# A change to a kernel

A Trainium2 kernel in raw Bass. Each change is traced through the code before it is run; then its result is given, and at the end why.

## The inputs

From the reference program:

~~~python
D_MODEL = 2048
BATCH = 1
SEQ = 256
DEPTH = 2
CHUNK = 64
N_A = DEPTH // 2
N_B = DEPTH - N_A
CONV_WIDTH = 31
SB_HEADS = 16
SB_HEAD_DIM = D_MODEL // SB_HEADS
Q_BLOCK = 128
PEER_HEADS = 8
N_KEYS = 128
N_EXPERTS = N_KEYS * N_KEYS
PEER_TOPK = 16
D_QUERY = 256
D_QHALF = D_QUERY // 2
TOKEN_BLOCK = 128
ALPHA = (2.0 * DEPTH) ** 0.25
DEEPNORM_BETA = (8.0 * DEPTH) ** -0.25
LN_EPS = 1e-5
kernel_name = "yoco_conformer_stickbreaking_peer"
_drawn_inputs = setup_inputs
def setup_inputs(seed: int = 0) -> dict:
    key = jax.random.key(seed)
    ks = jax.random.split(key, 20)
    D = D_MODEL
    f32 = jnp.float32
    nrm = lambda k, shape, scale: jax.random.normal(k, shape, f32) * scale
    return {
        "x": jax.random.normal(ks[0], (BATCH, SEQ, D), f32),
        "conv_w_in": nrm(ks[1], (N_A, D, 2 * D), D ** -0.5),
        "conv_b_in": nrm(ks[2], (N_A, 2 * D), 0.02),
        "conv_w_dw": nrm(ks[3], (N_A, CONV_WIDTH, 1, D), CONV_WIDTH ** -0.5),
        "conv_b_dw": nrm(ks[4], (N_A, D), 0.02),
        "conv_ln_g": 1.0 + nrm(ks[5], (N_A, D), 0.02),
        "conv_ln_b": nrm(ks[6], (N_A, D), 0.02),
        "conv_w_out": nrm(ks[7], (N_A, D, D), D ** -0.5 * DEEPNORM_BETA),
        "conv_b_out": nrm(ks[8], (N_A, D), 0.02),
        "attn_w_kv": jnp.concatenate([
            nrm(ks[9], (D, D), D ** -0.5),
            nrm(ks[10], (D, D), D ** -0.5 * DEEPNORM_BETA)], axis=1),
        "attn_w_q": nrm(ks[11], (N_B, D, D), D ** -0.5),
        "attn_w_o": nrm(ks[12], (N_B, D, D), D ** -0.5 * DEEPNORM_BETA),
        "peer_w_q": nrm(ks[13], (DEPTH, D, PEER_HEADS * D_QUERY), D ** -0.5),
        "peer_sub_keys": nrm(ks[14], (DEPTH, PEER_HEADS, 2, N_KEYS, D_QHALF), D_QHALF ** -0.5),
        "peer_u": nrm(ks[15], (DEPTH, N_EXPERTS, D), D ** -0.5),
        "peer_v": nrm(ks[16], (DEPTH, N_EXPERTS, D), DEEPNORM_BETA),
        "ln_g": 1.0 + nrm(ks[17], (DEPTH, 2, D), 0.02),
        "ln_b": nrm(ks[18], (DEPTH, 2, D), 0.02),
    }
def setup_inputs(seed=0):
    import zlib
    import numpy as np
    out = dict(_drawn_inputs(seed))
    spreads = {}
    factors = {}
    for name, (base, spread) in spreads.items():
        noise = np.random.default_rng([zlib.crc32(name.encode()), seed]).standard_normal(out[name].shape)
        drawn = base * np.exp(spread * noise) if base else spread * noise
        out[name] = __import__('jax').numpy.asarray(drawn.astype(out[name].dtype))
    for name, factor in factors.items():
        out[name] = (out[name] * factor).astype(out[name].dtype)
    return out
~~~

## The kernel

This version passes the check below. Parts that the changes do not touch are left out, as marked.

~~~python
from contextlib import ExitStack
import concourse.bass as bass
from concourse import mybir
F32 = mybir.dt.float32
F32R = mybir.dt.float32r
U32 = mybir.dt.uint32
ALU = mybir.AluOpType
ACT = mybir.ActivationFunctionType
AX_X = mybir.AxisListType.X
P = 128
LN_EPS = 1e-5
TOPK = 16
RING = 4
U_RING = 8
TURNED = (1, 5)
G_RING = 6
D_RING = 4
BATCH = 4
# ... lines 19 to 24 stand in the diff
LN_HEAD = 9
HEAD_STEPS = 31
PART_LOGITS = 1
# ... lines 28 to 36 left out
def build(nc, x, conv_w_in, conv_b_in, conv_w_dw, conv_b_dw, conv_ln_g, conv_ln_b, conv_w_out, conv_b_out,
          attn_w_kv, attn_w_q, attn_w_o, peer_w_q, peer_sub_keys, peer_u, peer_v, ln_g, ln_b, out):
    _, S, D = x.shape
    KC = D // P
    TB = S // P
# ... lines 42 to 44 left out
    LAYERS, PH, _, NKEY, DQ = peer_sub_keys.shape
    HC = PH * 2
    NEXP = peer_u.shape[1]
    SLOTS = PH * TOPK
    GROUPS = SLOTS // U_RING
    DOTTED = [s for s in range(U_RING) if s not in TURNED]
    NT, ND = len(TURNED), len(DOTTED)
    HALF = D // 2
# ... lines 53 to 58 stand in the diff
        return HEAD_STEPS * h + (PART_STEPS if h >= EARLY_HEADS else 0)
    def part_at(tb, half):
        n = 2 * tb + half
        return HEAD_STEPS * (PH if n else EARLY_HEADS) + PART_STEPS * n
    Q = D // 512
    PANELS = 8
    assert TB == 2 and KC == 16 and Q == 4 and NKEY == P and DQ == P and HC == KC
    P_OUT, P_WQ = 2 * PANELS, [3 * PANELS, 8 * PANELS]
    P_K, P_V, P_Q, P_O = 4 * PANELS, 5 * PANELS, 6 * PANELS, 7 * PANELS
# ... lines 68 to 72 left out
    U_K, U_V, U_Q, U_O = first_half(P_K), first_half(P_V), first_half(P_Q), first_half(P_O)
    TOKEN_MAJOR = (range(U_OUT, U_OUT + HALVES), range(U_V, U_V + HALVES), range(U_O, U_O + HALVES))
    with ExitStack() as ctx:
        def sb(name, shape, dt=F32):
            return ctx.enter_context(nc.sbuf_tensor(name, shape, dt))
        def sem(name):
            return ctx.enter_context(nc.semaphore(name))
        ps = ctx.enter_context(nc.psum_tensor("ps", [P, 8, 512], F32))
# ... lines 81 to 88 left out
        work = sb("work", [P, 20480])
# ... lines 90 to 99 left out
        stats = sb("stats", [P, TB, Q, 6])
        mv = sb("mv", [P, TB, 2])
        lnv = sb("lnv", [P, TB, 3])
        index = sb("index", [P, TB, SLOTS], U32)
        index_v = sb("index_v", [P, TB, SLOTS], U32)
# ... lines 105 to 107 left out
        coef = sb("coef", [P, TB, SLOTS])
# ... lines 109 to 172 left out
        hot = view(16384, SLOTS, TOPK)
# ... lines 174 to 185 left out
        u_row = [sem(f"u_row{i}") for i in range(U_RING)]
        g_row = [sem(f"g_row{i}") for i in range(G_RING)]
        v_all = [sem(f"v_all{i}") for i in range(D_RING)]
# ... lines 189 to 195 left out
        w_rounded, w_split = sem("w_rounded"), sem("w_split")
# ... lines 197 to 207 left out
        ln_steps = [sem(f"ln_steps{i}") for i in range(4)]
# ... lines 209 to 214 left out
        index_copied, pool_tick = sem("index_copied"), sem("pool_tick")
        u_used = sem("u_used")
        dot_x_turned, dot_x_taken = sem("dot_x_turned"), sem("dot_x_taken")
# ... lines 218 to 223 stand in the diff
        set_made, set_weighed, set_weighed_pool = sem("set_made"), sem("set_weighed"), sem("set_weighed_pool")
        set_used = sem("set_used")
        numbers_ready, numbers_taken = sem("numbers_ready"), sem("numbers_taken")
# ... lines 227 to 234 left out
        v_tab = peer_v.rearrange("l e (c d) -> (l e c) d", c=2)
        def panel_chan(slot):
            return ring[:, slot, :].rearrange("p (c n) -> p c n", c=KC)
        def panel_tok(slot):
            return ring[:, slot, :].rearrange("p (c n) -> p c n", c=2)
# ... lines 240 to 243 left out
        def raw_half(u):
            slot, m = (u // 2) % 2, u % 2
            if any(u in r for r in TOKEN_MAJOR):
                return panel_tok(slot)[:, m, :]
            return panel_chan(slot)[:, :, m * P:(m + 1) * P]
# ... lines 249 to 255 left out
        def turned_banks(h):
            return ps[:, Q + 2 * h:Q + 2 * h + 2, :].rearrange("p a (b c) -> p (a b) c", c=P)
        def add_tile(k):
# ... lines 259 to 264 stand in the diff
            return (Q + 2) * tb
        def mix_bank(tb, b):
            return 2 * tb + b
        def add_sum(tb):
            return ps[:, Q * tb:Q * tb + Q // 2, :].rearrange("p a b -> p (a b)")
# ... lines 270 to 278 left out
        def _(sp):
            for tb in range(TB):
                sp.dma_start(x_tok[:, tb, :], x[0, tb * P:(tb + 1) * P, :]).then_inc(x_loaded, 16)
            def by_columns(w):
                return w.rearrange("(c p) n -> p c n", p=P)
            def load_chan(w, n, col):
# ... lines 285 to 291 stand in the diff
            def load_keys(layer):
                sp.dma_start(sk_raw, peer_sub_keys[layer].rearrange("h c k d -> k (h c) d")).then_inc(sk_loaded, 16)
            sp.dma_start(vec_raw[0:NB_IN, :], conv_b_in.rearrange("l (r p) -> (l r) p", p=P)).then_inc(vec_loaded, 16)
            for i, w in enumerate((conv_b_dw, conv_ln_g, conv_ln_b)):
                at = NB_IN + i * KC
                sp.dma_start(vec_raw[at:at + KC, :], w.rearrange("l (r p) -> (l r) p", p=P)).then_inc(vec_loaded, 16)
            taps_by_row = conv_w_dw.rearrange("l w o (c p) -> (l w o c) p", p=P)
            RT = W * KC // 4
            sp.dma_start(taps_raw[0:RT, :, :], taps_by_row.rearrange("(r q) p -> q r p", q=RT)).then_inc(vec_loaded, 16)
# ... lines 301 to 303 left out
            sp.dma_start(bias_row[0:1, :], conv_b_out).then_inc(bias_loaded, 16)
            load_keys(0)
            with sp.Fori(1, 2 * PANELS // RING) as i:
                for s in range(RING):
                    sp.wait_ge(proj, 2 * RING * i + (2 * s - 2 * RING + (2 if s % 2 else 3)))
                    sp.dma_start(panel_chan(s), by_columns(w_in)[:, :, bass.ds(i * 512 + ((s % 2) * D + (s // 2) * 256), 256)]) \
                      .then_inc(panel[s], 16)
            def load_split(w, n, p, token_major=False, col=0):
                local = n - P_OUT
                if local < 2:
                    sp.wait_ge(proj, IN_HALVES - 5 + local)
                elif n >= P_K + 2 or n < P_K:
                    sp.wait_ge(w_split, 2 * (local - 1))
# ... lines 317 to 320 left out
                sp.dma_start(to, src).then_inc(panel[local % 2], 16)
            for p in range(PANELS):
                load_split(conv_w_out[0], P_OUT + p, p, True)
                if p == 1:
                    sp.wait_ge(pe_conv, 1)
                    load_rows(0)
            for p in range(PANELS):
                load_split(peer_w_q[0], P_WQ[0] + p, p)
# ... lines 329 to 335 stand in the diff
                        sp.dma_start(all_v[:, k, :], rows[bass.ds(i * (D_RING * P) + k * P, P), HALF:D]).then_inc(v_all[k], 16)
                sp.wait_ge(mix_taken, 2 + BATCHES * TB * (layer + 1))
                for k in range(D_RING):
                    row = full * D_RING + k
                    if k == 2:
                        sp.wait_ge(d_used, D_RING + layer * NKEY + full * D_RING)
                        load_rows(2 * layer + 1)
                    if k >= 2:
                        sp.wait_ge(d_used, D_RING + layer * NKEY + row - 1)
                    sp.dma_start(last_v[:, k % 2, :], rows[row * P:(row + 1) * P, HALF:D]).then_inc(v_last[k % 2], 16)
            load_v(0)
            sp.wait_ge(d_used, D_RING + NKEY)
# ... lines 348 to 354 left out
            for p in range(PANELS):
                load_split(attn_w_o[0], P_O + p, p, True)
                if p == 2:
                    sp.wait_ge(o_split, HEADS)
                    load_keys(1)
            for p in range(PANELS):
                load_split(peer_w_q[1], P_WQ[1] + p, p)
# ... lines 362 to 368 stand in the diff
        @block.gpsimd
        def _(pool):
            pool.memset(ones[:, :], 1.0).then_inc(consts, 1)
# ... lines 372 to 385 left out
            pool.sem_inc(pool_free, 1)
# ... lines 387 to 389 left out
            def convolve(first, last):
                with pool.Fori(first, last) as i:
                    pool.wait_ge(glu_done, i * 4 + 5)
                    pool.sem_inc(pool_tick, 1)
                    pool.wait_ge(pool_fed, i * 2 + 2)
                    pool.sem_inc(pool_tick, 1)
                    pool.wait_ge(pool_steps, i * STEPS + STEPS)
                    pool.sem_inc(pool_tick, 1)
                    pool.tensor_scalar(pool_sum, pool_pad[:, 0:S], pool_tap[:, 0:1], pool_tap[:, W:W + 1],
                                       ALU.mult, ALU.add).then_inc(pool_steps, 1)
                    product(1).then_inc(pool_steps, 1)
                    for w in range(1, W):
# ... lines 402 to 404 left out
                        pool.tensor_tensor(out=pool_sum, in0=pool_sum, in1=pool_prod[:, w % 3, :], op=ALU.add).then_inc(pool_steps, 1)
                    pool.wait_ge(pool_steps, i * STEPS + 2 * STEPS)
                    pool.sem_inc(pool_tick, 1)
                    chunk = conv[:, bass.ds(i * 4, 1), :].rearrange("p a b -> p (a b)")
# ... lines 409 to 415 left out
            def split_half(u):
                pool.wait_ge(w_rounded, u + 1)
                pool.wait_ge(proj, buffer_free(u))
                whole = u in TOKEN_MAJOR[0]
                for q in range(Q):
                    part = slice(q * 512, (q + 1) * 512) if whole else (slice(None), slice(q * Q, (q + 1) * Q))
                    last = pool.tensor_tensor(out=half_as(w_lo, u)[:, part] if whole else half_as(w_lo, u)[:, part[1], :],
                                              in0=raw_half(u)[:, part] if whole else raw_half(u)[:, part[1], :],
                                              in1=(half_as(w_hi, u)[:, part] if whole else half_as(w_hi, u)[:, part[1], :]).bitcast(F32),
                                              op=ALU.subtract)
                last.then_inc(w_split, 1)
            for u in range(2):
                split_half(U_OUT + u)
            for layer in range(LAYERS):
                pool.wait_ge(w_split, U_WQ[layer])
                def copy_numbers(half, tb, slots, copies):
                    pool.tensor_copy(index_now[:, half, :], index[:, tb, slots]).then_inc(index_copied, 1)
                    pool.wait_ge(index_copied, copies)
                    pool.sem_inc(pool_tick, 1)
                def gather_tile(half, s, turns, uses):
                    if s in TURNED:
                        pool.wait_ge(u_turned, turns + (2 * TURNED.index(s) + 2))
                    else:
                        pool.wait_ge(u_used, uses + (DOTTED.index(s) + 1))
                    pool.sem_inc(pool_tick, 1)
                    pool.indirect_dma_start(
                        u_tile(s), None, u_tab,
# ... lines 443 to 449 stand in the diff
                    else:
                        copy_numbers(half, tb, bass.ds(i * (2 * U_RING) + first, U_RING), i * 2 + copies)
                    for s in range(U_RING):
                        gather_tile(half, s, n * (2 * NT) if i is None else i * (4 * NT) + n * (2 * NT),
                                    n * ND if i is None else i * (2 * ND) + n * ND)
                opening = layer * TB * GROUPS
                for u in range(HALVES):
                    split_half(U_WQ[layer] + u)
# ... lines 458 to 464 stand in the diff
                for s in range(2, RING):
                    gather_tile(0, s, opening * 2 * NT, opening * ND)
                pool.wait_ge(proj, 2 * (P_WQ[layer] + PANELS))
                for s in range(RING, U_RING):
                    gather_tile(0, s, opening * 2 * NT, opening * ND)
                gather_group(0, 1, 1)
                with pool.Fori(0, GROUPS // 4 - 1) as i:
                    for half in range(2):
                        gather_group(0, 2 + half, half, i)
                for tb, part in ((0, 1), (1, 0), (1, 1)):
                    pool.wait_ge(route[layer], part_at(tb, part) + PART_INDEX)
                    with pool.Fori(0, GROUPS // 4) as i:
                        for half in range(2):
# ... lines 478 to 484 stand in the diff
                        add_tile(n % G_RING), None, v_tab,
                        bass.IndirectOffsetOnAxis(ap=index_v[:, n % TB, n // TB:n // TB + 1], axis=0)).then_inc(g_row[n % G_RING], 16)
                for n in range(G_RING):
                    if n == 2:
                        pool.wait_ge(h_steps, 2 + 2 * NT * GROUPS * TB * (layer + 1))
                    gather_add(n)
                pool.wait_ge(slot_taken, layer * TB + 2)
                for r in range(ROUNDS):
# ... lines 493 to 498 left out
                    if r < FIRST_ADDS:
                        gather_add(G_RING + r)
                for n in range(G_RING + FIRST_ADDS, OPEN_GATHERS):
                    gather_add(n)
                def gather_adds(half, first_slot, count, copies, n):
                    pool.tensor_copy(index_add[:, half, :, 0:count], index_v[:, :, first_slot]).then_inc(index_copied, 1)
                    pool.wait_ge(index_copied, copies)
                    pool.sem_inc(pool_tick, 1)
                    for k in range(TB * count):
                        pool.wait_ge(g_used, n + k)
                        pool.sem_inc(pool_tick, 1)
# ... lines 510 to 521 stand in the diff
            pe.sem_inc(u_turned, 2 * NT)
            pe.sem_inc(h_steps, 2)
            pe.sem_inc(set_used, SETS)
            def turn_x(n):
                for tb in range(TB):
                    if n == 0 and tb == 0:
# ... lines 528 to 534 stand in the diff
                        mm.then_inc(xt_ready, 1)
            def passes(k, u, hi, lo, cols, x_cols):
                for w, xx in ((w_hi, hi), (w_hi, lo), (w_lo, hi)):
                    yield half_as(w, u)[:, k, cols] if cols is not None else half_as(w, u), xx[:, k, x_cols]
            def multiply_chan(u, j):
                for k in range(KC):
                    for t, (w, xx) in enumerate(passes(k, u, x_hi, x_lo, slice(0, P), slice(0, S))):
                        mm = pe.matmul(ps[:, j, 0:S], w, xx, start=(k == 0 and t == 0), stop=(k == KC - 1 and t == 2))
                mm.then_inc(proj, 1)
            def split_chan(u0, taken0):
                with pe.Fori(0, HALVES // 8) as i:
                    for j in range(8):
                        pe.wait_ge(w_split, i * 8 + (u0 + j + 1))
                        pe.wait_ge(chunk_taken, i * 8 + (taken0 + j + 1))
                        multiply_chan(u0 + j, j)
            def split_tok(u0, hi, lo, ready, add):
                def multiply(k, tb):
                    for q in range(Q):
                        if k == KC - 1 and q:
                            mm.then_inc(bank_sum, 1)
                        for t, (w, xx) in enumerate(passes(k, u0 + k, hi, lo, None, slice(tb * P, (tb + 1) * P))):
                            mm = pe.matmul(ps[:, Q * tb + q, :], xx, w[:, q * 512:(q + 1) * 512],
                                           start=(not add and k == 0 and t == 0), stop=(k == KC - 1 and t == 2),
                                           skip_group_check=True)
                    return mm
                for k in range(KC):
                    pe.wait_ge(w_split, u0 + k + 1)
# ... lines 562 to 568 left out
            def residual(tb, q):
                return pe.matmul(ps[:, Q * tb + q, :], alpha_ident[:, :], x_tok[:, tb, q * 512:(q + 1) * 512],
# ... lines 571 to 614 left out
            for n, k in enumerate(CONV_ORDER):
                if n == EARLY_SUMS:
                    pe.wait_ge(glu_done, 4 + KC)
                    pe.wait_ge(bias_loaded, 16)
                    for b in range(6):
                        if b >= Q:
                            wait_shifted(pe, PE_CHUNKS[b - Q])
# ... lines 622 to 634 left out
            def peer(layer):
# ... lines 636 to 644 left out
                with pe.Fori(0, PANELS // RING) as i:
                    for s in range(RING):
                        for m in range(2):
                            j = 2 * s + m
                            pe.wait_ge(w_split, i * 8 + (U_WQ[layer] + j + 1))
# ... lines 650 to 666 left out
                def turn_coef(tb):
                    pe.wait_ge(numbers_taken, (layer + 1) * TB)
                    pe.wait_ge(coef_done, layer * TB + tb + 1)
                    pe.transpose(ps[:, coef_bank(tb), 0:P], coef[:, tb, :], ident[:, :]).then_inc(slot_ready, 1)
# ... lines 671 to 746 left out
                for i in range(full):
                    for k in range(D_RING):
                        pe.wait_ge(v_all[k], (layer * full + i + 1) * 16)
                        weigh(i * D_RING + k, all_v[:, k, :]).then_inc(d_used, 1)
                for k in range(D_RING):
                    pe.wait_ge(v_last[k % 2], (2 * layer + k // 2 + 1) * 16)
                    mm = weigh(full * D_RING + k, last_v[:, k % 2, :]).then_inc(d_used, 1)
# ... lines 754 to 760 left out
            for t in range(-2, HEADS + 3):
                if t + 2 < HEADS:
                    h = t + 2
                    pe.wait_ge(w_split, U_Q + h + 1)
# ... lines 765 to 798 left out
            for b in range(6):
                if b == 4:
                    pe.wait_ge(o_split, HEADS)
                residual(b // Q, b % Q)
# ... lines 803 to 805 left out
        def _(act):
            act.sem_inc(chunk_taken, 8)
            act.sem_inc(mix_taken, 2)
            act.sem_inc(u_taken, 2)
            act.sem_inc(score_taken, 8)
            def take_x(n):
                for b in range(8):
                    tb, j = b // Q, b % Q
                    act.wait_ge(xt_ready, 8 * n + b + 1)
                    to = x_hi if n else x_chan
                    act.activation(to[:, 4 * j:4 * j + 4, tb * P:(tb + 1) * P],
                                   ps[:, b, :].rearrange("p (a b) -> p a b", a=4), ACT.Copy).then_inc(xt_taken, 1)
            def norm(n, tb):
# ... lines 819 to 825 stand in the diff
                    n = P_OUT + u // 2
                    act.wait_ge(panel[n % 2], 16 * landed(n))
                act.wait_ge(proj, buffer_free(u))
                act.activation(half_as(w_hi, u), raw_half(u), ACT.Copy).then_inc(w_rounded, 1)
            def exp_of(layer, tb, half):
                act.wait_ge(route[layer], part_at(tb, half) + PART_LOGITS)
                part = logits[:, half * (PH // 2):(half + 1) * (PH // 2), :]
# ... lines 833 to 846 left out
            with act.Fori(0, KC // 4) as i:
                for b in range(4):
                    act.wait_ge(proj, i * 8 + (2 * b + 2))
                    act.sem_inc(act_tick, 1)
                    act.wait_ge(glu_done, i * 4 + (b + 3))
                    act.sem_inc(act_tick, 1)
                    act.activation(sig[:, b % 2, :], ps[:, b, S:2 * S], ACT.Sigmoid,
                                   bias=vec[:, bass.ds(i * 4 + (KC + b), 1)]).then_inc(sig_ready, 1)
# ... lines 855 to 859 left out
            for k in CONV_ORDER[KC // 2:]:
                if k == CONV_ORDER[-1]:
                    act.wait_ge(pe_conv, 2)
                    for u in range(2):
                        round_half(U_OUT + u)
# ... lines 865 to 882 left out
            def peer(layer):
# ... lines 884 to 911 left out
                def gelu_of(tb):
                    n = layer * TB + tb
                    act.wait_ge(u_used, ND * (1 + (n + 1) * GROUPS))
                    act.wait_ge(h_taken, NT * (1 + (n + 1) * GROUPS))
                    act.activation(coef[:, tb, :], coef[:, tb, :], ACT.Gelu).then_inc(gelu_done, 1)
# ... lines 917 to 936 left out
                def take_turned(tb, i):
                    for e in range(NT):
                        n = (layer * TB + tb) * GROUPS * NT + e
                        for h in range(2):
                            act.wait_ge(u_turned, i * (2 * NT) + (2 * NT + 2 * n + h + 1))
                            act.sem_inc(act_tick, 1)
                            act.wait_ge(h_steps, i * (2 * NT) + (2 * n + h + 1))
                            act.sem_inc(act_tick, 1)
# ... lines 945 to 955 left out
                with act.Fori(12, GROUPS) as i:
# ... lines 957 to 973 left out
                with act.Fori(0, DOUBLE) as i:
# ... lines 975 to 977 left out
                with act.Fori(2 * DOUBLE, GROUPS) as i:
# ... lines 979 to 983 left out
                def weigh_set(i, m):
                    act.wait_ge(set_made, i * SETS + (layer * ROUNDS * SETS + m + 1))
                    for k in range(PAIR):
                        last = act.activation(hot_set[:, m, 0, k, :], hot_set[:, m, 0, k, :], ACT.Copy,
                                              scale=by_slot[:, 1, 2, bass.ds(i * (SETS * PAIR) + (m * PAIR + k), 1)])
# ... lines 989 to 995 left out
                with act.Fori(0, 1) as i:
                    weigh_round(i, True)
                with act.Fori(1, ROUNDS) as i:
# ... lines 999 to 1009 stand in the diff
                c = u - 2
                if c < U_V:
                    act.wait_ge(proj, IN_HALVES + c + 1)
                    act.activation(k_t[:, c - U_K, :], ps[:, c % 8, 0:S], ACT.Copy).then_inc(chunk_taken, 1)
                elif c == U_Q - 1:
                    act.wait_ge(first_sum, 2)
                    for b in range(8):
                        if b == Q:
                            act.wait_ge(proj, 2 * P_Q)
                        act.activation(v_tok[:, b // Q, (b % Q) * 512:(b % Q + 1) * 512], ps[:, b, :], ACT.Copy).then_inc(v_taken, 1)
            act.preload_act_table_set("natural_log_exp_and_others")
            for t in range(-1, HEADS + 3):
                if t + 3 < HEADS + 2:
                    round_half(U_Q + t + 3)
                if t + 1 < HEADS:
                    h = t + 1
                    act.wait_ge(proj, IN_HALVES + U_Q + h + 1)
# ... lines 1027 to 1047 left out
            for u in range(2, HALVES):
                round_half(U_O + u)
            peer(1)
        @block.vector
        def _(dve):
            dve.sem_inc(u_used, ND)
            dve.sem_inc(h_taken, NT)
            dve.sem_inc(g_used, G_RING)
            dve.sem_inc(glu_done, 4)
# ... lines 1057 to 1063 left out
            def gated(i, b, to):
                dve.wait_ge(sig_ready, i * 4 + (b + 1))
                dve.scalar_tensor_tensor(out=to, in0=ps[:, b, 0:S], scalar=column(i * 4 + b),
                                         in1=sig[:, b % 2, :], op0=ALU.add, op1=ALU.mult).then_inc(glu_done, 1)
# ... lines 1068 to 1073 left out
            def chunk_steps(i, b, at, pad, e, shift):
# ... lines 1075 to 1078 left out
                dve.tensor_scalar(acc_c[:, e, :], pad[:, 0:S], tap_c[:, e, 0:1],
                                  column(i * 4 + (NB_IN + b)), ALU.mult, ALU.add).then_inc(conv_steps, 1)
                chunk = conv[:, bass.ds(i * 4 + b, 1), :].rearrange("p a b -> p (a b)")
                for w in range(1, W):
                    dve.wait_ge(conv_steps, at + (1 + w))
                    dve.scalar_tensor_tensor(out=acc_c[:, e, :] if w < W - 1 else chunk, in0=pad[:, w:w + S], scalar=tap_c[:, e, w:w + 1],
                                             in1=acc_c[:, e, :], op0=ALU.mult, op1=ALU.add).then_inc(conv_steps, 1)
# ... lines 1086 to 1096 left out
            def convolve_last():
# ... lines 1098 to 1110 left out
                for n, k in enumerate(PE_CHUNKS):
                    dve.wait_ge(pe_conv, n + 1)
                    dve.scalar_tensor_tensor(out=conv[:, k, :], in0=ps[:, Q + n, 0:S], scalar=vec[:, NB_IN + k:NB_IN + k + 1], in1=pilot,
                                             op0=ALU.add, op1=ALU.subtract).then_inc(shifted, 1)
# ... lines 1115 to 1132 left out
            dve.scalar_tensor_tensor(out=ch_rstd[:, 0, :], in0=ps[:, 6, 0:S], scalar=LN_EPS, in1=ch_msq,
                                     op0=ALU.add, op1=ALU.subtract).then_inc(ch_steps, 1)
# ... lines 1135 to 1151 left out
            def split_half(u):
                dve.wait_ge(w_rounded, u + 1)
                dve.wait_ge(proj, buffer_free(u))
                dve.tensor_tensor(out=half_as(w_lo, u), in0=raw_half(u), in1=half_as(w_hi, u).bitcast(F32),
                                  op=ALU.subtract).then_inc(w_split, 1)
# ... lines 1157 to 1164 left out
            dve.wait_ge(w_split, U_OUT + 2)
            for u in range(2, HALVES):
                split_half(U_OUT + u)
# ... lines 1168 to 1177 stand in the diff
                dve.tensor_scalar(lnv[:, tb, 0:1], mv[:, tb, 1:2], LN_EPS, None, ALU.add).then_inc(ln_steps[n], 1)
                dve.wait_ge(rows_loaded, 32 * (n + 1))
                for c in range(2):
                    cols = slice(c * HALF, (c + 1) * HALF)
                    of = ps[:, Q * tb + 2 * c:Q * tb + 2 * c + 2, :].rearrange("p a b -> p (a b)")
                    dve.scalar_tensor_tensor(out=of, in0=of, scalar=mv[:, tb, 0:1], in1=ln_rows[:, 0, cols],
                                             op0=ALU.subtract, op1=ALU.mult).then_inc(ln_steps[n], 1)
                dve.wait_ge(ln_act[n], tb + 1)
                dve.reciprocal(lnv[:, tb, 2:3], lnv[:, tb, 1:2]).then_inc(ln_steps[n], 1)
                dve.wait_ge(ln_steps[n], at + LN_HEAD)
                for q in range(Q):
                    cols = slice(q * 512, (q + 1) * 512)
                    dve.scalar_tensor_tensor(out=x_tok[:, tb, cols], in0=ps[:, Q * tb + q, :], scalar=lnv[:, tb, 2:3],
                                             in1=ln_rows[:, 1, cols], op0=ALU.mult, op1=ALU.add).then_inc(ln_steps[n], 1)
# ... lines 1192 to 1207 left out
            def route_keys(layer, h):
                dve.wait_ge(score_taken, 8 + HC * layer + 2 * h + 2)
                top16(lambda r: key_s[:, r // 2, 2 * h + r % 2, :], lambda r: key_i[:, r // 2, 2 * h + r % 2, :],
                      lambda r: score[:, r // 2, (2 * h + r % 2) * NKEY:(2 * h + r % 2 + 1) * NKEY], 2 * TB, head_at(h), route[layer])
            def route_pairs(layer, h):
                done = route[layer]
                at = head_at(h) + 20
                dve.tensor_tensor(out=pair_s[:, :, :].rearrange("p t (a b) -> p t a b", a=TOPK),
                                  in0=key_s[:, :, 2 * h, :].unsqueeze(3).to_broadcast([P, TB, TOPK, TOPK]),
                                  in1=key_s[:, :, 2 * h + 1, :].unsqueeze(2).to_broadcast([P, TB, TOPK, TOPK]),
                                  op=ALU.add).then_inc(done, 1)
                dve.wait_ge(done, at + 1)
                top16(lambda r: best_s[:, r, h, :], lambda r: best_j[:, r, h, :], lambda r: pair_s[:, r, :], TB, at + 1, done)
            HH, HS = PH // 2, SLOTS // 2
            def part_numbers(layer, tb, half):
# ... lines 1223 to 1237 left out
            def part_key(layer, tb, half, c):
                done = route[layer]
                at = part_at(tb, half) + 6 + 3 * c
                slots = slice(half * HS, (half + 1) * HS)
                keys = key_f[:, half * (HC // 2):(half + 1) * (HC // 2), :].rearrange("p (h c) k -> p h c k", c=2)
# ... lines 1243 to 1250 left out
                dve.tensor_reduce(row_e[:, tb, c, slots], hot_s, AX_X, ALU.add).then_inc(done, 1)
                dve.wait_ge(done, at + 3)
            def part_index(layer, tb, half):
                done = route[layer]
                at = part_at(tb, half)
                heads, slots = slice(half * HH, (half + 1) * HH), slice(half * HS, (half + 1) * HS)
                dve.scalar_tensor_tensor(out=row_f[:, 0, slots], in0=row_e[:, tb, 0, slots], scalar=float(NKEY), in1=row_e[:, tb, 1, slots],
                                         op0=ALU.mult, op1=ALU.add).then_inc(done, 1)
                dve.wait_ge(done, at + 13)
                dve.tensor_scalar(index[:, tb, slots], row_f[:, 0, slots], float(layer * NEXP), None, ALU.add).then_inc(done, 1)
                dve.tensor_scalar(index_v[:, tb, slots], row_f[:, 0, slots], 2.0, float(2 * layer * NEXP), ALU.mult, ALU.add).then_inc(done, 1)
                dve.wait_ge(route_exp, 2 * TB * layer + 2 * tb + half + 1)
                dve.tensor_reduce(gsum[:, 0, heads], logits[:, heads, :], AX_X, ALU.add).then_inc(done, 1)
# ... lines 1264 to 1269 left out
            def x_low(n):
                for b in range(8):
                    tb, j = b // Q, b % Q
                    dve.wait_ge(xt_taken, 8 * n + b + 1)
                    part = (slice(None), slice(4 * j, 4 * j + 4), slice(tb * P, (tb + 1) * P))
                    dve.tensor_tensor(out=x_lo[part], in0=ps[:, b, :].rearrange("p (a b) -> p a b", a=4),
                                      in1=x_hi[part].bitcast(F32), op=ALU.subtract).then_inc(x_split, 1)
            def peer(layer):
                def sublayer_sum(tb, q):
                    if q < Q - 1:
                        dve.wait_ge(bank_sum, ((Q - 1) * TB) * 2 * layer + (Q - 1) * tb + q + 1)
                    elif tb == 0:
                        dve.wait_ge(first_sum, 2 * layer + 1)
                    else:
                        dve.wait_ge(proj, 2 * P_WQ[layer])
# ... lines 1285 to 1292 stand in the diff
                def dot(tb, s, landed_at, slot):
                    dve.wait_ge(u_row[s], landed_at)
                    dve.scalar_tensor_tensor(out=u_tile(s), in0=u_tile(s), scalar=1.0, in1=x_tok[:, tb, :],
                                             op0=ALU.mult, op1=ALU.mult, accum_out=coef[:, tb, slot]).then_inc(u_used, 1)
                def take_dot(tb, e, steps, slot):
                    dve.wait_ge(h_steps, steps)
                    block = ps[:, 2 + e, 0:P]
                    dve.scalar_tensor_tensor(out=block, in0=block, scalar=1.0, in1=ident[:, :],
                                             op0=ALU.mult, op1=ALU.mult, accum_out=coef[:, tb, slot]).then_inc(h_taken, 1)
                def dots(tb, first, last):
                    base = (layer * TB + tb) * GROUPS
                    with dve.Fori(first, last) as i:
                        for s in range(U_RING):
                            if s in TURNED:
                                e = TURNED.index(s)
                                take_dot(tb, e, i * (2 * NT) + (2 * ((base - 1) * NT + e) + 4), bass.ds(i * U_RING + s - U_RING, 1))
                            else:
                                dot(tb, s, i * 16 + (base + 1) * 16, bass.ds(i * U_RING + s, 1))
                def last_dot(tb, e):
                    s = TURNED[e]
                    take_dot(tb, e, 2 * (((layer * TB + tb + 1) * GROUPS - 1) * NT + e) + 4, slice(SLOTS - U_RING + s, SLOTS - U_RING + s + 1))
                def opening_dots(tb, first, last):
                    for s in range(first, last):
                        if s not in TURNED:
                            dot(tb, s, ((layer * TB + tb) * GROUPS + 1) * 16, slice(s, s + 1))
                        elif tb:
                            last_dot(tb - 1, TURNED.index(s))
# ... lines 1320 to 1329 stand in the diff
                        dve.wait_ge(mix_ready, layer * BATCHES + b - 1)
                    if layer and b < 2:
                        dve.wait_ge(set_used, SETS + layer * ROUNDS * SETS)
# ... lines 1333 to 1356 left out
                opening_dots(0, RING, U_RING)
# ... lines 1358 to 1380 left out
                dots(0, 13, GROUPS)
                opening_dots(1, 0, U_RING)
# ... lines 1383 to 1392 left out
                dve.wait_ge(numbers_taken, (layer + 1) * TB)
                dve.wait_ge(mix_ready, (layer + 1) * BATCHES)
                for e in range(NT):
# ... lines 1396 to 1423 stand in the diff
                    split_half(U_Q + t + 3)
                if 0 <= t - 2 < HEADS:
                    h = t - 2
# ... lines 1427 to 1437 left out
                if 0 <= t - 1 < HEADS:
# ... lines 1439 to 1441 left out
                    dve.scalar_tensor_tensor(out=s, in0=att[:, h % 5, :], scalar=0.0, in1=s,
                                             op0=ALU.max, op1=ALU.add).then_inc(z_soft, 1)
# ... lines 1444 to 1459 left out
            for u in range(2, HALVES):
                split_half(U_O + u)
# ... lines 1462 to 1478 left out
~~~

## The check

Each version is built for the chip and then run in the instruction-level simulator with its race detector on. The run must end, and the outputs must be finite and agree with the reference within bounds. A version can fail by a data race, a semaphore race, a deadlock, NaN or inf, wrong values, a read of memory that it has not written, or a refusal by the build. The simulator fills memory that was never written with NaN and refuses most reads of bytes that still belong to an earlier tile. The race detector takes semaphore waits and drains, with what follows from them, as order. Queue order serves between TensorE's matmuls and transposes, except in the row-tile case below; on another engine it does not order a compute instruction's write after an earlier compute instruction's read, whatever the distance. It also counts as data races, when nothing orders them, two engines on one PSUM bank and 32-partition quadrant, reads included; two matmuls from different row tiles of one tiling mode into one bank and quadrant; and two Pool instructions in which different Q7 cores both read or both write the same 16 partitions, the cores being counted from each operand's start partition. A wait on an engine's compute instruction covers its earlier compute instructions. Most reads of SBUF or PSUM bytes last written under another tensor's name are refused, padding included.

## Change 1, to the kernel above

~~~diff
--- before.py
+++ after.py
@@ -19,6 +19,7 @@
 SETS = 4
 PAIR = 2
 FIRST_ADDS = 10
+TAIL = 12
 OPEN_GATHERS = 24
 DOUBLE = 2
 LN_STEPS = 13
@@ -53,6 +54,8 @@
     TILES = TB * SLOTS
     BATCHES = P // BATCH
     ROUNDS = P // (SETS * PAIR)
+    LOOP_ADDS = (TILES - TAIL) // G_RING // 2 * 2 * G_RING
+    V_COPIES = (LOOP_ADDS - OPEN_GATHERS) // G_RING
     ALPHA = (2.0 * LAYERS) ** 0.25
     SCALE = float(P) ** -0.5
     def head_at(h):
@@ -218,6 +221,8 @@
         u_turned, u_taken = sem("u_turned"), sem("u_taken")
         h_steps, h_taken = sem("h_steps"), sem("h_taken")
         g_used, d_used = sem("g_used"), sem("d_used")
+        tail_row = [sem(f"tail_row{i}") for i in range(TAIL)]
+        dense_stats = sem("dense_stats")
         gelu_done, coef_done = sem("gelu_done"), sem("coef_done")
         slot_ready, slot_taken = sem("slot_ready"), sem("slot_taken")
         hot_made, hot_ready = sem("hot_made"), sem("hot_ready")
@@ -259,6 +264,14 @@
             if k < 4:
                 return work[:, 16384 + k * HALF:16384 + (k + 1) * HALF]
             return more_add[:, k - 4, :]
+        def early_banks(n):
+            return Q // 2 if n % 2 else 0
+        def norm_at(n, tb):
+            return (LN_STEPS - early_banks(n)) * tb
+        def row_done(n, tb, q):
+            return norm_at(n, tb) + LN_HEAD - early_banks(n) + q + 1
+        def tail_tile(j):
+            return work[:, j * HALF:(j + 1) * HALF]
         def dense_bank(tb, q):
             return Q * tb + q
         def coef_bank(tb):
@@ -285,7 +298,7 @@
                 sp.dma_start(panel_chan(n % RING), by_columns(w)[:, :, col:col + 256]).then_inc(panel[n % RING], 16)
             def load_rows(n):
                 if n and n % 2 == 0:
-                    sp.wait_ge(ln_steps[n - 1], TB * LN_STEPS)
+                    sp.wait_ge(ln_steps[n - 1], norm_at(n - 1, TB))
                 for i, w in enumerate((ln_g, ln_b)):
                     sp.dma_start(ln_rows[:, i, :], w[n // 2, n % 2:n % 2 + 1, :].partition_broadcast(P)) \
                       .then_inc(rows_loaded, 16)
@@ -329,7 +342,7 @@
             def load_v(layer):
                 rows = peer_v[layer]
                 full = NKEY // D_RING - 1
-                sp.wait_ge(ln_steps[2 * layer], TB * LN_STEPS)
+                sp.wait_ge(ln_steps[2 * layer], norm_at(2 * layer, TB))
                 with sp.Fori(0, full) as i:
                     for k in range(D_RING):
                         sp.wait_ge(d_used, i * D_RING + (layer * NKEY + k + 1))
@@ -362,7 +375,7 @@
             load_v(1)
             for tb in range(TB):
                 for half in range(2):
-                    sp.wait_ge(ln_steps[3], LN_STEPS * tb + LN_HEAD + 2 * half + 2)
+                    sp.wait_ge(ln_steps[3], row_done(3, tb, 2 * half + 1))
                     cols = slice(half * (D // 2), (half + 1) * (D // 2))
                     sp.dma_start(out[0, tb * P:(tb + 1) * P, cols], x_tok[:, tb, cols]).then_inc(stored, 16)
             sp.wait_ge(stored, 16 * TB * 2)
@@ -443,7 +456,7 @@
                         bass.IndirectOffsetOnAxis(ap=index_now[:, half, s:s + 1], axis=0)).then_inc(u_row[s], 16)
                 def gather_group(tb, group, half, i=None):
                     n = (layer * TB + tb) * GROUPS + group
-                    copies = layer * (TB * GROUPS + SLOTS // 3 + 1 - OPEN_GATHERS // G_RING) + tb * GROUPS + group + 1
+                    copies = layer * (TB * GROUPS + V_COPIES) + tb * GROUPS + group + 1
                     first = group * U_RING
                     if i is None:
                         copy_numbers(half, tb, slice(first, first + U_RING), copies)
@@ -458,7 +471,7 @@
                     if u == HALVES - 2:
                         pool.wait_ge(route[layer], part_at(0, 0) + PART_INDEX)
                         pool.wait_ge(w_split, U_WQ[layer] + HALVES - 2)
-                        copy_numbers(0, 0, slice(0, U_RING), layer * (TB * GROUPS + SLOTS // 3 + 1 - OPEN_GATHERS // G_RING) + 1)
+                        copy_numbers(0, 0, slice(0, U_RING), layer * (TB * GROUPS + V_COPIES) + 1)
                         for s in range(2):
                             gather_tile(0, s, opening * 2 * NT, opening * ND)
                 pool.wait_ge(w_split, U_WQ[layer] + HALVES)
@@ -478,7 +491,7 @@
                             gather_group(tb, part * (GROUPS // 2) + half, half, i)
                 per = G_RING // TB
                 opened = OPEN_GATHERS // G_RING
-                copied = layer * (TB * GROUPS + SLOTS // per + 1 - opened) + TB * GROUPS - opened
+                copied = layer * (TB * GROUPS + V_COPIES) + TB * GROUPS - opened
                 def gather_add(n):
                     pool.wait_ge(g_used, layer * TILES + n + 1)
                     pool.indirect_dma_start(
@@ -510,12 +523,22 @@
                         pool.indirect_dma_start(
                             add_tile(k), None, v_tab,
                             bass.IndirectOffsetOnAxis(ap=index_add[:, half, k % TB, k // TB:k // TB + 1], axis=0)).then_inc(g_row[k], 16)
-                with pool.Fori(opened // 2, SLOTS // (2 * per)) as i:
+                with pool.Fori(opened // 2, LOOP_ADDS // (2 * G_RING)) as i:
                     for half in range(2):
                         gather_adds(half, bass.ds(i * (2 * per) + half * per, per), per, i * 2 + (copied + half + 1),
                                     i * (2 * G_RING) + (layer * TILES + half * G_RING + 1))
-                rest = SLOTS // per * per
-                gather_adds(0, slice(rest, SLOTS), SLOTS - rest, copied + SLOTS // per + 1, layer * TILES + TB * rest + 1)
+                for n in range(LOOP_ADDS, TILES - TAIL):
+                    gather_add(n)
+                pool.wait_ge(d_used, D_RING + (layer + 1) * NKEY)
+                for j in range(TAIL):
+                    n = TILES - TAIL + j
+                    pool.indirect_dma_start(
+                        tail_tile(j), None, v_tab,
+                        bass.IndirectOffsetOnAxis(ap=index_v[:, n % TB, n // TB:n // TB + 1], axis=0)).then_inc(tail_row[j], 16)
+                if layer == 0:
+                    pool.wait_ge(w_split, U_K)
+                    for u in range(2):
+                        split_half(U_K + u)
         @block.tensor
         def _(pe):
             pe.sem_inc(d_used, D_RING)
@@ -528,7 +551,7 @@
                         pe.wait_ge(x_loaded, 16 * TB)
                     for j in range(KC // 4):
                         if n:
-                            pe.wait_ge(ln_steps[n - 1], LN_STEPS * tb + LN_HEAD + j + 1)
+                            pe.wait_ge(ln_steps[n - 1], row_done(n - 1, tb, j))
                         for c in range(4):
                             mm = pe.transpose(ps[:, Q * tb + j, c * P:(c + 1) * P],
                                               x_tok[:, tb, (4 * j + c) * P:(4 * j + c + 1) * P], ident[:, :])
@@ -819,7 +842,7 @@
                 if tb == 0 or n % 2:
                     act.preload_act_table(ACT.Sqrt)
                 v = lnv[:, tb, :]
-                act.wait_ge(ln_steps[n], LN_STEPS * tb + 6)
+                act.wait_ge(ln_steps[n], norm_at(n, tb) + 6 - early_banks(n))
                 act.activation(v[:, 1:2], v[:, 0:1], ACT.Sqrt).then_inc(ln_act[n], 1)
             def round_half(u):
                 if u % 2 == 0:
@@ -999,11 +1022,12 @@
                     weigh_round(i, False)
                 with act.Fori(ROUNDS - 1, ROUNDS) as i:
                     take_round(i, 1)
-                for tb in range(TB):
-                    norm(2 * layer + 1, tb)
+                norm(2 * layer + 1, 0)
+                if layer == 0:
+                    for u in range(2):
+                        round_half(U_K + u)
+                norm(2 * layer + 1, 1)
             peer(0)
-            for u in range(2):
-                round_half(U_K + u)
             take_x(2)
             for u in range(U_K + 2, U_Q + 2):
                 round_half(u)
@@ -1168,10 +1192,13 @@
                 if u + 2 < KC:
                     conv_low(u + 2)
             def norm(n, tb, wait_bank):
-                at = LN_STEPS * tb
-                for q in range(Q):
+                taken = early_banks(n)
+                at = norm_at(n, tb) - taken
+                for q in range(Q - taken):
                     wait_bank(q)
                     dve.bn_stats(stats[:, tb, q, :], ps[:, Q * tb + q, :]).then_inc(ln_steps[n], 1)
+                if taken:
+                    dve.wait_ge(dense_stats, (n // 2 + 1) * TB * taken)
                 dve.wait_ge(ln_steps[n], at + 4)
                 dve.bn_aggr(mv[:, tb, :], stats[:, tb, :, :]).then_inc(ln_steps[n], 1)
                 dve.wait_ge(ln_steps[n], at + 5)
@@ -1285,8 +1312,6 @@
                 def mixer_sum(tb, q):
                     if q == 0:
                         dve.wait_ge(g_used, G_RING + (layer + 1) * TILES - 1 + tb)
-                    if q == Q // 2:
-                        dve.wait_ge(d_used, D_RING + (layer + 1) * NKEY)
                 for tb in range(TB):
                     norm(2 * layer, tb, lambda q: sublayer_sum(tb, q))
                 x_low(1 + 2 * layer)
@@ -1320,10 +1345,10 @@
                 def weights(tb):
                     dve.wait_ge(gelu_done, layer * TB + tb + 1)
                     dve.tensor_tensor(out=coef[:, tb, :], in0=coef[:, tb, :], in1=gate[:, tb, :], op=ALU.mult).then_inc(coef_done, 1)
-                def add(k, tb, n, slot):
-                    dve.wait_ge(g_row[k], n[0])
+                def add(landed_in, tile, tb, n, slot):
+                    dve.wait_ge(landed_in, n[0])
                     dve.wait_ge(g_used, n[1])
-                    dve.scalar_tensor_tensor(out=add_sum(tb), in0=add_tile(k), scalar=coef[:, tb, slot], in1=add_sum(tb),
+                    dve.scalar_tensor_tensor(out=add_sum(tb), in0=tile, scalar=coef[:, tb, slot], in1=add_sum(tb),
                                              op0=ALU.mult, op1=ALU.add).then_inc(g_used, 1)
                 def masks(b):
                     if layer or b:
@@ -1396,28 +1421,41 @@
                     last_dot(1, e)
                 weights(1)
                 mask_round(0)
-                uses = [-(-(TILES - k) // G_RING) for k in range(G_RING)]
+                uses = [-(-(TILES - TAIL - k) // G_RING) for k in range(G_RING)]
+                def ring_add(n):
+                    k = n % G_RING
+                    add(g_row[k], add_tile(k), n % TB, ((layer * uses[k] + n // G_RING + 1) * 16, G_RING + layer * TILES + n - 1),
+                        slice(n // TB, n // TB + 1))
                 for n in range(ROUNDS):
                     if n:
                         mask_round(n)
                     else:
                         dve.wait_ge(x_scaled, (layer + 1) * TB)
                     if n < FIRST_ADDS:
-                        add(n % G_RING, n % TB, ((layer * uses[n % G_RING] + n // G_RING + 1) * 16, G_RING + layer * TILES + n - 1),
-                            slice(n // TB, n // TB + 1))
-                with dve.Fori(0, (TILES - FIRST_ADDS) // G_RING) as i:
+                        ring_add(n)
+                turns = (TILES - TAIL - FIRST_ADDS) // G_RING - 1
+                with dve.Fori(0, turns) as i:
                     for m in range(G_RING):
                         n = FIRST_ADDS + m
                         k = n % G_RING
-                        add(k, n % TB, (i * 16 + (layer * uses[k] + n // G_RING + 1) * 16, i * G_RING + (G_RING + layer * TILES + n - 1)),
+                        add(g_row[k], add_tile(k), n % TB,
+                            (i * 16 + (layer * uses[k] + n // G_RING + 1) * 16, i * G_RING + (G_RING + layer * TILES + n - 1)),
                             bass.ds(i * (G_RING // TB) + n // TB, 1))
+                for n in range(FIRST_ADDS + turns * G_RING, TILES - TAIL):
+                    ring_add(n)
+                dve.wait_ge(d_used, D_RING + (layer + 1) * NKEY)
+                for tb in range(TB):
+                    for q in range(Q // 2, Q):
+                        dve.bn_stats(stats[:, tb, q, :], ps[:, Q * tb + q, :]).then_inc(dense_stats, 1)
+                for j in range(TAIL):
+                    n = TILES - TAIL + j
+                    add(tail_row[j], tail_tile(j), n % TB, ((layer + 1) * 16, G_RING + layer * TILES + n - 1), slice(n // TB, n // TB + 1))
                 for tb in range(TB):
                     norm(2 * layer + 1, tb, lambda q: mixer_sum(tb, q))
             peer(0)
-            dve.wait_ge(w_split, U_K)
-            split_half(U_K)
             x_low(2)
-            for u in range(U_K + 1, U_Q + 2):
+            dve.wait_ge(w_split, U_K + 2)
+            for u in range(U_K + 2, U_Q + 2):
                 split_half(u)
             for t in range(-1, HEADS + 3):
                 if t + 3 < HEADS + 2:
~~~

### Trace

1. The diff, in order.
 - Constants: TAIL = 12, LOOP_ADDS, V_COPIES.
 - Semaphores: tail_row[12] and dense_stats.
 - Helpers: early_banks, norm_at, row_done; tail_tile(j) = work[:, j*1024:(j+1)*1024].
 - SP: three ln_steps thresholds.
 - Pool: copy counts on index_copied; shorter add loop; single gathers; 12 tail gathers behind d_used; in layer 0 the two K splits (w_lo, w_split).
 - PE: turn_x threshold.
 - ACT: norm threshold; rounding of K halves 0 and 1 placed between the two norms of layer 0.
 - DVE: norm has two fewer counted steps for odd n; mixer_sum loses its d_used wait; add takes a semaphore and a tile; ring_add; shorter loop; early bn_stats on banks 2, 3, 6, 7; tail adds; K splits dropped, wait w_split U_K + 2.

2. Pool counts. TILES = 256, so LOOP_ADDS = 244//6//2*2*6 = 240 and V_COPIES = 216/6 = 36. The loop is Fori(2, 20): 18 trips of 2 copies, 36 in all. In layer 0 copied = 32 - 4 = 28. At i=2, half 0 the wait is 4+28+1 = 33, after the 32 u copies. At i=19, half 1 it is 38+28+2 = 68. Layer 1 opens with 68+1 = 69. The slots at i=19 are 114 to 119, tiles up to 239. gather_add then takes 240 to 243 on ring tiles 0 to 3, and the tail takes 244 to 255. All tiles are covered once.

3. Ring reuse. gather_add(240) waits g_used ≥ 241. The seed is 6, so 241 means adds 0 to 234 have ended, and tile 234 was the former user of slot 0. Layer 1 tile 0 waits 257, which means adds through 250 have ended, while the last ring tile is 243. Index_v rows read by tail gathers are rewritten only in layer 1, after tail adds that waited the full 16 on tail_row[j]. The ring side closes.

4. DVE counts. uses = 41, 41, 41, 41, 40, 40. turns = 234//6 - 1 = 38, so the loop covers 10 to 237. At i=0, n=10, k=4: g_row[4] ≥ 32, the second landing. At i=37, m=5: tile 15+222 = 237, k=3, landing 2+1+37 = 40, and 237//6+1 = 40. The slot is 37*3+7 = 118 = 237//2. The remainder is 238 to 243; tile 243 needs landing 41. In layer 1 the base is uses[k]*16, so both sides agree. Add n waits 6+256l+n-1, which means add n-2 has ended, the last one on the same tb accumulator. Tail adds keep this: tile 244 waits 249 in layer 0. Its own tail semaphore gets 16 per layer, waited at (layer+1)*16. No shared semaphore is filled by two transfers in flight.

5. LayerNorm counts. Even n keeps 13 steps per tb. Odd n has 2 stats, aggregate, epsilon, 2 centring steps, reciprocal, 4 rows: 11. For tb=0, at = -2: aggregate waits 2, the epsilon step's wait is 3, ACT waits 0+6-2 = 4, the row wait is 7, and row_done(n,0,0) = 8. For tb=1, norm_at = 11, at = 9: the waits are 13, 14, 15 and 18, and row_done(n,1,0) = 19. load_rows waits 22. These match the increments.

6. Early statistics. Are the dense banks complete, and is stats free? DVE waits d_used ≥ 4+(layer+1)*128, the same value that mixer_sum used, before reading banks 2, 3, 6, 7. The remaining adds write banks 0, 1, 4, 5. dense_stats reaches 4 per layer and norm waits (n//2+1)*4. The prior reader of stats is bn_aggr in norm(2*layer), whose completion DVE waited at at+5. The removed wait is replaced by an earlier one on the same engine. DVE waits g_used for 254 adds before norm of tb 0, all of that tb's tiles, and for all 256 at tb 1.

7. Tail gathers: who last used work[:, 0:12288]? The declared views there are left out. Everything feeding the dense products is covered by d_used 132 or 260, since the wait covers PE's earlier reads and the chain that fed them. Later writers such as the `k_t` copies wait proj; that follows PE turn_x, which follows norm rows, which follow all tail adds. The `v_tok` copies wait first_sum likewise.

8. A sharper question: SP also waits d_used 132 and then loads K panels into ring slots 0 and 1; does ring lie inside work[0:16384]? Four slots of 4096 floats are 16384 floats, the size of work below the add tiles. If so, tail tiles 0 to 7 would race with the panel loads. The line defining ring is left out. The printed file has only 4-byte dtypes, and a dense weight store of 128 rows by 256 tokens would be 32768 floats, the sum of a separate ring and the lower work. That reading makes both waits on d_used natural, but it is an inference. No printed line shows an overlap, so this stays open as a risk and not a finding.

9. K splits. ACT: round_half(U_K+0/1) waits the panel landing and proj. Pool waits w_split U_K, then w_rounded U_K+u+1, then writes the channel form in four k slices, `half_as(w_lo, u)[:, part[1], :]`, as for U_WQ. The increments are U_K+1 and U_K+2. DVE waits U_K+2 before its own next split, so w_split has one ordered sequence. The buffers held no PE operand after buffer_free and d_used. All operands are SBUF, legal for Pool.

10. Deadlock through ACT? ACT now needs panel P_K before norm(1,1), and DVE norm(1,1) needs ln_act 2. SP loads P_K after d_used 132. If load_rows(2), which waits ln_steps[1] ≥ 22, stood before the first K load, there would be a cycle. Its place is left out. The explicit d_used wait just before the hidden loads would be redundant if load_rows(2) came first, because norm 1 already implies it. That points to K loads first. Pool's order is tail gathers, then splits; the tail adds do not need the splits, so no cycle arises there. PE's dense work needs no Pool action after the ring gathers.

11. Neighbours. Pool issues 12 tail gathers back to back, each to its own tile and semaphore, so no WAW is present. The Trainium skill (DMA page) says the full 16 marks landed data; each DVE add waits the full value. ACT Copy between two Sqrt norms is followed by preload_act_table for odd n. The ScalarE page lists copy in every set.

12. Weighing. All printed counts close. The riskiest new access is the tail gathers into the lower work region, closed against dense use by `pool.wait_ge(d_used, D_RING + (layer + 1) * NKEY)`. What remains is a possible race with K panel loads if ring shares that region, and less likely a cycle at load_rows(2). The forecast is that the version passes.

Verdict before the run: it passes the check (chance of passing: 71 in 100).

### Result

The version passed the check.

## Why change 1 passed

A near version failed with a semaphore race:

~~~text
SemaphoreRace: PE (I-5755) waits for semaphore $158 ln_steps1 >= 10, which can be met by DVE (I-14967) (incremented it to 1), DVE (I-14968) (incremented it to 2), DVE (I-14970) (incremented it to 3), DVE (I-14972) (incremented it to 4), DVE (I-14974) (incremented it to 5), DVE (I-14976) (incremented it to 6), DVE (I-14978) (incremented it to 7), DVE (I-14979) (incremented it to 8), DVE (I-14981) (incremented it to 9), DVE (I-14983) (incremented it to 10) and also by DVE (I-14967) (incremented it to 1), DVE (I-14968) (incremented it to 2), DVE (I-14970) (incremented it to 3), DVE (I-14972) (incremented it to 4), DVE (I-14974) (incremented it to 5), DVE (I-14976) (incremented it to 6), DVE (I- [cut]
~~~

From that version to this one (the hunks that bear on the fault; 4 others are left out):

~~~diff
--- before.py
+++ after.py
@@ -265,4 +265,10 @@
                 return work[:, 16384 + k * HALF:16384 + (k + 1) * HALF]
             return more_add[:, k - 4, :]
+        def early_banks(n):
+            return Q // 2 if n % 2 else 0
+        def norm_at(n, tb):
+            return (LN_STEPS - early_banks(n)) * tb
+        def row_done(n, tb, q):
+            return norm_at(n, tb) + LN_HEAD - early_banks(n) + q + 1
         def tail_tile(j):
             return work[:, j * HALF:(j + 1) * HALF]
@@ -546,5 +552,5 @@
                     for j in range(KC // 4):
                         if n:
-                            pe.wait_ge(ln_steps[n - 1], LN_STEPS * tb + LN_HEAD + j + 1)
+                            pe.wait_ge(ln_steps[n - 1], row_done(n - 1, tb, j))
                         for c in range(4):
                             mm = pe.transpose(ps[:, Q * tb + j, c * P:(c + 1) * P],
@@ -1187,12 +1193,11 @@
                     conv_low(u + 2)
             def norm(n, tb, wait_bank):
-                at = LN_STEPS * tb
-                for q in range(Q):
-                    if n % 2 and q >= Q // 2:
-                        dve.wait_ge(dense_stats, (n // 2 + 1) * TB * (Q // 2))
-                        dve.sem_inc(ln_steps[n], 1)
-                    else:
-                        wait_bank(q)
-                        dve.bn_stats(stats[:, tb, q, :], ps[:, Q * tb + q, :]).then_inc(ln_steps[n], 1)
+                taken = early_banks(n)
+                at = norm_at(n, tb) - taken
+                for q in range(Q - taken):
+                    wait_bank(q)
+                    dve.bn_stats(stats[:, tb, q, :], ps[:, Q * tb + q, :]).then_inc(ln_steps[n], 1)
+                if taken:
+                    dve.wait_ge(dense_stats, (n // 2 + 1) * TB * taken)
                 dve.wait_ge(ln_steps[n], at + 4)
                 dve.bn_aggr(mv[:, tb, :], stats[:, tb, :, :]).then_inc(ln_steps[n], 1)
~~~

The fragile place is the step count in `norm` for odd n. Banks 2 and 3 of each block already have their statistics, so two counted steps disappear.

The near version kept the count at 13 with `dve.sem_inc(ln_steps[n], 1)` as filler. The Trainium skill's PSUM page states the deciding rule: a sequencer-only increment waits only for dispatch of earlier engine instructions, not for their completion. After the tb 0 row writes are issued, the waits before the tb 1 fillers concern sums and `dense_stats`, not those rows. The fillers could therefore fire at count 9, while the first row write was still running.

PE's near wait was 0+9+0+1 = 10, in `turn_x`. The message lists I-14967 to I-14983 as one way to reach 10. The other list is cut, so a tb 1 filler as its tenth increment is likely, not named. PE could then transpose `x_tok` columns that the row write had not yet replaced.

The passing version drops the fillers: `taken = early_banks(n)`, `at = norm_at(n, tb) - taken`. Every `ln_steps` increment in `norm` now rides on a DVE engine instruction. PE waits `row_done(n - 1, tb, j)`: 8 for tb 0, first row, and 19 for tb 1. `dve.wait_ge(dense_stats, (n // 2 + 1) * TB * taken)` asks 4, then 8, and orders the early statistics before `bn_aggr`.

On a chip. No chip run of this version is shown, and a pass in the simulator leaves that open.

The trace in hindsight. The forecast was right. Step 5 decided it with correct counts: 11 steps per block, 8, 19 and 22. It did not ask which kind of instruction supplies each increment, the point the near version fails on.

Step 6 is false in "waits g_used for 254 adds before norm of tb 0". The wait is 6+256-1 = 261 in layer 0, which less the seed of 6 is 255 adds. Tile 254, the last of tb 0, is the 255th.

Steps 7, 8 and 10 rested on left-out lines: the lower `work` views, the place of `ring` and the place of `load_rows(2)`. The pass settles the feared race with the panel loads and the cycle for the simulator only; it does not show where `ring` lies.

To carry over. When counted instructions leave a step sequence shared across blocks, recount every waiter, and check that no sequencer-only increment stands in for them unless it is ordered after each wait that does not count it, or after the increments that wait counts: otherwise it can fire before the previous block's engine writes complete and satisfy a wait meant for those.
